# A change to a kernel

A Trainium2 kernel in raw Bass. Each change is traced through the code before it is run; then its result is given, and at the end why.

## The inputs

From the reference program:

~~~python
D_MODEL = 1024
BATCH = 1
SEQ = 1024
DEPTH = 1
HEAD_DIM = 128
ATTN_GROUPS = ((128, 1), (512, 4), (2048, 16))
N_GROUPS = 3
HEADS_PER_GROUP = 4
ATTN_QKV_W = N_GROUPS * HEADS_PER_GROUP * HEAD_DIM
ATTN_OUT = HEADS_PER_GROUP * HEAD_DIM
CONV_CH = 512
CONV_WIDTH = 31
N_MEM = 256
N_XHEADS = 4
XATTN_W = N_XHEADS * HEAD_DIM
N_BRANCH = 3
D_FF = 2816
FFN_CONV_WIDTH = 3
N_BUCKETS = 32
MAX_DISTANCE = 2048
N_REL_HEADS = N_GROUPS * HEADS_PER_GROUP
RMS_EPS = 1e-6
LN_EPS = 1e-5
N_IN = 3 * ATTN_QKV_W + 2 * CONV_CH + XATTN_W + N_BRANCH * D_MODEL
IN_SPLITS = (ATTN_QKV_W, 2 * ATTN_QKV_W, 3 * ATTN_QKV_W,
             3 * ATTN_QKV_W + CONV_CH, 3 * ATTN_QKV_W + 2 * CONV_CH,
             3 * ATTN_QKV_W + 2 * CONV_CH + XATTN_W)
kernel_name = "hybrid_gated_dilated_conformer_block"
_drawn_inputs = setup_inputs
def setup_inputs(seed: int = 0) -> dict:
    key = jax.random.key(seed)
    ks = iter(jax.random.split(key, 32))
    nrm = lambda shape, scale: scale * jax.random.normal(next(ks), shape, jnp.float32)
    L = DEPTH
    return {
        "x": nrm((BATCH, SEQ, D_MODEL), 1.0),
        "mem": nrm((BATCH, N_MEM, D_MODEL), 1.0),
        "rel_bias_table": nrm((N_BUCKETS, N_REL_HEADS), 0.2),
        "attn_norm_w": 1.0 + nrm((L, D_MODEL), 0.02),
        "w_in": nrm((L, D_MODEL, N_IN), D_MODEL ** -0.5),
        "b_gate": nrm((L, N_BRANCH * D_MODEL), 0.02),
        "q_norm_w": 1.0 + nrm((L, N_GROUPS, HEAD_DIM), 0.02),
        "k_norm_w": 1.0 + nrm((L, N_GROUPS, HEAD_DIM), 0.02),
        "w_attn_o": nrm((L, ATTN_OUT, D_MODEL), ATTN_OUT ** -0.5),
        "conv_dw_w": nrm((L, CONV_WIDTH, CONV_CH), CONV_WIDTH ** -0.5),
        "conv_dw_b": nrm((L, CONV_CH), 0.02),
        "conv_ln_w": 1.0 + nrm((L, CONV_CH), 0.02),
        "conv_ln_b": nrm((L, CONV_CH), 0.02),
        "w_conv_o": nrm((L, CONV_CH, D_MODEL), CONV_CH ** -0.5),
        "mem_norm_w": 1.0 + nrm((L, D_MODEL), 0.02),
        "w_mem_kv": nrm((L, D_MODEL, 2 * XATTN_W), D_MODEL ** -0.5),
        "xq_norm_w": 1.0 + nrm((L, HEAD_DIM), 0.02),
        "xk_norm_w": 1.0 + nrm((L, HEAD_DIM), 0.02),
        "w_cross_o": nrm((L, XATTN_W, D_MODEL), XATTN_W ** -0.5),
        "w_out": nrm((L, D_MODEL, D_MODEL), D_MODEL ** -0.5),
        "ffn_norm_w": 1.0 + nrm((L, D_MODEL), 0.02),
        "w_up": nrm((L, D_MODEL, 2 * D_FF), D_MODEL ** -0.5),
        "ffn_conv_w": nrm((L, FFN_CONV_WIDTH, 2 * D_FF), FFN_CONV_WIDTH ** -0.5),
        "ffn_conv_b": nrm((L, 2 * D_FF), 0.02),
        "w_down": nrm((L, D_FF, D_MODEL), D_FF ** -0.5),
    }
def setup_inputs(seed=0):
    import zlib
    import numpy as np
    out = dict(_drawn_inputs(seed))
    spreads = {}
    factors = {'rel_bias_table': 4.21,
     'attn_norm_w': 6.904,
     'b_gate': 8.0,
     'q_norm_w': 8.0,
     'k_norm_w': 8.0,
     'conv_dw_b': 22.068,
     'conv_ln_w': 33.485,
     'conv_ln_b': 35.491,
     'mem_norm_w': 8.0,
     'xq_norm_w': 8.0,
     'xk_norm_w': 8.0,
     'ffn_norm_w': 15.25,
     'ffn_conv_b': 15.006}
    for name, (base, spread) in spreads.items():
        noise = np.random.default_rng([zlib.crc32(name.encode()), seed]).standard_normal(out[name].shape)
        drawn = base * np.exp(spread * noise) if base else spread * noise
        out[name] = __import__('jax').numpy.asarray(drawn.astype(out[name].dtype))
    for name, factor in factors.items():
        out[name] = (out[name] * factor).astype(out[name].dtype)
    return out
~~~

## The kernel

This version passes the check below. Parts that the changes do not touch are left out, as marked.

~~~python
import math
from contextlib import ExitStack
import numpy as np
import concourse.bass as bass
from concourse import mybir
F32 = mybir.dt.float32
F32R = mybir.dt.float32r
ALU = mybir.AluOpType
ACT = mybir.ActivationFunctionType
AX = mybir.AxisListType
P = 128
S = 1024
D = 1024
NT = S // P
# ... lines 15 to 18 left out
NG = 3
# ... lines 20 to 25 left out
N_MEM = 256
MT = N_MEM // P
# ... lines 28 to 85 left out
def build(nc, x, mem, rel_bias_table, attn_norm_w, w_in, b_gate, q_norm_w, k_norm_w, w_attn_o, conv_dw_w,
# ... lines 87 to 93 left out
    with ctx:
# ... lines 95 to 99 left out
        whi = at("whi", RING * slot_bytes, [RING, CW], F32R)
        wlo = at("wlo", 2 * RING * slot_bytes, [RING, CW], F32R)
        ACTS = 3 * RING * slot_bytes
        act_hi = at("act_hi", ACTS, [KT, S], F32R)
        act_lo = at("act_lo", ACTS + KT * S * 4, [KT, S], F32R)
        SMALL = ACTS + 2 * KT * S * 4
        ident = at("ident", SMALL, [P])
        mirror_sb = at("mirror_sb", SMALL + 512, [P])
        vecs = at("vecs", SMALL + 1024, [NVECS])
        STATS = SMALL + 1024 + (NVECS * 4 + 31) // 32 * 32
        sumsq = at("sumsq", STATS, [NT])
        meansq = at("meansq", STATS + 32, [NT])
        rstd = at("rstd", STATS + 64, [2, NT])
        minus_half = at("minus_half", STATS + 128, [NT])
        softstat = at("softstat", STATS + 160, [4, 2, NH])
        recip_l = at("recip_l", STATS + 288, [2, NH])
        moments = at("moments", STATS + 320, [2, 8])
        ln_sums = at("ln_sums", STATS + 384, [6])
        row_stats = at("row_stats", STATS + 416, [3, NT + MT])
        row_sumsq, row_meansq, row_scale = (row_stats[:, i, :] for i in range(3))
        FREE = (STATS + 536 + 511) // 512 * 512
        psum = ctx.enter_context(nc.psum_tensor("psum", [P, 8, CW], F32))
        def banks(b, n=2):
            return psum[:, b:b + n, :].rearrange("p b c -> p (b c)")
        bias_lines = nc.dram_tensor("bias_lines", (NG, NH, LINE), F32).ap()
        group_out = [nc.dram_tensor(f"group_out{g}", (S, NH * HD + 2 * NH), F32).ap() for g in range(NG)]
        h_dram = nc.dram_tensor("h_scratch", (S, D), F32).ap()
        def sem(name):
            return ctx.enter_context(nc.semaphore(name))
        w_loaded = [sem(f"w_loaded{p}") for p in range(RING)]
        w_hi = sem("w_hi")
        w_lo = [sem("w_lo_even"), sem("w_lo_odd")]
        w_freed = sem("w_freed")
        def load_slot(sp, turn, pos, src):
            if not (isinstance(turn, int) and turn == 0):
                sp.wait_ge(w_lo[pos % 2], 4 * (turn - 1) + pos // 2 + 1)
            sp.dma_start(stage[:, pos, :], src).then_inc(w_loaded[pos], 16)
        def split_hi(act, turn, pos):
            act.wait_ge(w_loaded[pos], 16 * (turn + 1))
            if not (isinstance(turn, int) and turn == 0):
                act.wait_ge(w_freed, RING * (turn - 1) + pos + 1)
            nc.scalar.copy(whi[:, pos, :], stage[:, pos, :]).then_inc(w_hi, 1)
        def split_lo(dve, turn, pos):
            dve.wait_ge(w_hi, RING * turn + pos + 1)
            nc.vector.tensor_tensor(wlo[:, pos, :], stage[:, pos, :], whi[:, pos, :].bitcast(F32),
                              ALU.subtract).then_inc(w_lo[pos % 2], 1)
        def wait_slot(pe, turn, pos):
            pe.wait_ge(w_lo[pos % 2], 4 * turn + pos // 2 + 1)
        def splits_act(act, turn, first=0, end=RING):
            for pos in range(first, end):
                split_hi(act, turn, pos)
        def splits_dve(dve, turn, first=0, end=RING):
            for pos in range(first, end):
                split_lo(dve, turn, pos)
        def piece(w, k, col):
            return w[k * P:(k + 1) * P, col:col + CW]
        sources = []
        for col in (0, CW):
            sources.append([piece(w_mem_kv, k, col) for k in range(KT)])
        for g in range(NG):
            for col in (COL_K, COL_V, COL_Q):
                sources.append([piece(w_in, k, col + g * CW) for k in range(KT)])
        for col in (COL_GLU, COL_VAL, COL_XQ):
            sources.append([piece(w_in, k, col) for k in range(KT)])
        for b, gate in enumerate((2, 1, 0)):
            pieces = []
            for j in range(2):
                pieces += [piece(w_in, k, COL_GATE + gate * D + j * CW) for k in range(KT)]
                pieces += [piece(w_branch_o[b], k, j * CW) for k in range(FT)]
            sources += [pieces[i * RING:(i + 1) * RING] for i in range(3)]
        for j in range(2):
            sources.append([piece(w_out, k, j * CW) for k in range(KT)])
        def load_turns(sp, first, last):
            for turn in range(first, last):
                for pos in range(RING):
                    load_slot(sp, turn, pos, sources[turn][pos])
        def three(pe, dst, lhs, rhs, first, last):
            nc.tensor.matmul(dst, lhs[1], rhs[0], start=first, stop=False, skip_group_check=True)
            nc.tensor.matmul(dst, lhs[0], rhs[1], start=False, stop=False, skip_group_check=True)
            return nc.tensor.matmul(dst, lhs[0], rhs[0], start=False, stop=last, skip_group_check=True)
# ... lines 180 to 193 stand in the diff
            for k in range(KT):
                if first:
                    wait_slot(pe, turn, k)
                mm = three(pe, psum[:, gemm_bank(index), :], lhs(k), (whi[:, k, :], wlo[:, k, :]), k == 0, k == KT - 1)
                if last:
                    mm.then_inc(w_freed, 1)
                elif k == KT - 1:
                    mm.then_inc(gemm_done, 1)
                if between:
                    between(k)
        def wait_gemm(eng, index):
            if index < 2 * MT:
                chunk, last = index // MT, index % MT == MT - 1
            else:
                chunk, last = 2 + (index - 2 * MT) // NT, (index - 2 * MT) % NT == NT - 1
            if chunk < BASE_GLU // RING:
                turn = chunk
            elif chunk == BASE_GLU // RING:
                turn = BASE_CROSS // RING
            else:
                turn = BASE_WOUT // RING + chunk - BASE_GLU // RING - 1
            if last:
                eng.wait_ge(w_freed, RING * (turn + 1))
            else:
                eng.wait_ge(gemm_done, index + 1 - chunk)
        def act_tile(tokens):
            return lambda k: (act_hi[:, k, tokens], act_lo[:, k, tokens])
        def group_tile(g, t):
            def pick(a, k):
                if g == 0:
                    return a[:, k, t * P:(t + 1) * P]
                if g == 1:
                    r, b = t // 2, t % 2
                    return a[:, k, r + b * 4 * P:r + (b + 1) * 4 * P - 3:4]
                return a[:, k, t:t + 8 * P - 7:8]
            return lambda k: (pick(act_hi, k), pick(act_lo, k))
        row_ss = sem("row_ss")
        row_ms = sem("row_ms")
        row_rstd = sem("row_rstd")
        row_scaled = sem("row_scaled")
        row_tr = sem("row_tr")
        row_hi = sem("row_hi")
        row_lo = sem("row_lo")
        class Rows:
            def __init__(self, before, rows, junk, tiles, batch, wcol, hi, lo, stat=0, banks=lambda b: (4, 5, 6, 7)):
                self.rows, self.junk, self.tiles, self.batch, self.wcol = rows, junk, tiles, batch, wcol
                self.hi, self.lo, self.stat, self.banks = hi, lo, stat, banks
                self.tile0 = before.tile0 + before.tiles if before else 0
                self.batch0 = before.batch0 + before.tiles // before.batch if before else 0
                self.bank0 = before.bank0 + before.tiles // before.batch * KT if before else 0
            def bank(self, b, k):
                return self.banks(b)[k % 4]
        def rows_act_squares(act, r, which, ready):
            for t in which:
                ready(act, t)
                if r.tile0 + t >= 1:
                    act.wait_ge(row_ss, r.tile0 + t)
                nc.scalar.activation(r.junk[:], r.rows[:, t, :], ACT.Square,
                                     accum_out=row_sumsq[:, r.stat + t:r.stat + t + 1]).then_inc(row_ss, 1)
        def rows_pool(pool, r, b):
            s = slice(r.stat + b * r.batch, r.stat + (b + 1) * r.batch)
            pool.wait_ge(row_ss, r.tile0 + (b + 1) * r.batch)
            nc.gpsimd.tensor_scalar(row_meansq[:, s], row_sumsq[:, s], 1.0 / D, RMS_EPS, ALU.mult,
                                    ALU.add).then_inc(row_ms, 1)
            pool.wait_ge(row_ms, r.batch0 + b + 1)
            nc.gpsimd.tensor_tensor(row_scale[:, s], row_meansq[:, s], minus_half[:, 0:r.batch],
                                    ALU.pow).then_inc(row_rstd, 1)
        def rows_dve_scale(dve, r, b):
            dve.wait_ge(row_rstd, r.batch0 + b + 1)
            for t in range(b * r.batch, (b + 1) * r.batch):
                nc.vector.tensor_scalar(r.rows[:, t, :], r.rows[:, t, :], row_scale[:, r.stat + t:r.stat + t + 1],
                                        None, ALU.mult).then_inc(row_scaled, 1)
        def rows_pe_bank(pe, r, b, k):
            n = r.bank0 + b * KT + k
            if n >= 4:
                pe.wait_ge(row_lo, n - 3)
            if r.bank(b, k) < 2:
                pe.wait_ge(gemm_freed, io + 2 * NT)
            for i in range(r.batch):
                mm = nc.tensor.transpose(psum[:, r.bank(b, k), i * P:(i + 1) * P],
# ... lines 274 to 291 left out
        mem_rows = at("mem_rows", FREE + 4096, [MT, D])
# ... lines 293 to 304 left out
        MEM_KV = [("mk_hi", [NH, N_MEM]), ("mk_lo", [NH, N_MEM]), ("mv_hi", [MT, CW]), ("mv_lo", [MT, CW])]
        new_kv = [at("new_" + name, FREE + 74752 + i * 4096, shape, F32R) for i, (name, shape) in enumerate(MEM_KV)]
        kv_dram = [nc.dram_tensor(name, [P] + shape, F32).ap() for name, shape in MEM_KV]
        mr = Rows(None, mem_rows, x_junk, MT, MT, V_MEM_NORM, mem_hi, mem_lo, NT)
# ... lines 309 to 343 left out
        hn_sq = sem("hn_sq")
        hn_ss = sem("hn_ss")
# ... lines 346 to 349 left out
        hn_lo = sem("hn_lo")
# ... lines 351 to 360 left out
        o_read = sem("o_read")
# ... lines 362 to 369 left out
        def norm_act_square(act, n, index, sq):
# ... lines 371 to 373 left out
            nc.scalar.activation(sq[:], psum[:, gemm_bank(index), :], ACT.Square).then_inc(hn_sq, 1)
# ... lines 375 to 385 left out
        def norm_dve_scale(dve, n, index, qn):
# ... lines 387 to 389 left out
            nc.vector.tensor_tensor(qn[:].rearrange("p (h d) -> p h d", h=NH),
                                    psum[:, gemm_bank(index), :].rearrange("p (h d) -> p h d", h=NH),
                                    rstd[:, n % 2, 0:NH].unsqueeze(2).to_broadcast([P, NH, HD]),
                                    ALU.mult).then_inc(gemm_freed, 1)
        def norm_pe(pe, n, index, qn):
            pe.wait_ge(gemm_freed, index + 1)
            if n >= 1:
                pe.wait_ge(hn_lo, n)
            for h in range(NH):
                tr = nc.tensor.transpose(psum[:, norm_bank(n), h * HD:(h + 1) * HD], qn[:, h * HD:(h + 1) * HD], ident[:])
            tr.then_inc(hn_tr, 1)
        def norm_heads(n):
            return psum[:, norm_bank(n), :].rearrange("p (h t) -> p h t", h=NH)
# ... lines 403 to 407 left out
        def norm_dve_lo(dve, n, wcol, hi, lo):
            dve.wait_ge(hn_hi, n + 1)
            nc.vector.scalar_tensor_tensor(lo, norm_heads(n), vecs[:, wcol:wcol + 1], hi.bitcast(F32), ALU.mult,
                                           ALU.subtract).then_inc(hn_lo, 1)
        def values_hi(act, n, index, hi):
            wait_gemm(act, index)
            nc.scalar.copy(hi, psum[:, gemm_bank(index), :]).then_inc(v_hi_done, 1)
        def values_lo(dve, n, index, hi, lo):
            dve.wait_ge(v_hi_done, n + 1)
            nc.vector.tensor_tensor(lo, psum[:, gemm_bank(index), :], hi.bitcast(F32), ALU.subtract).then_inc(gemm_freed, 1)
        mem_tiles = [lambda k, t=t: (mem_hi[:, k, t * P:(t + 1) * P], mem_lo[:, k, t * P:(t + 1) * P])
                     for t in range(MT)]
        def key_cols(a, t):
            return a[:, :, t * P:(t + 1) * P]
        def memory_stage():
# ... lines 423 to 438 left out
            def scalar(act):
                rows_act_squares(act, mr, range(MT), lambda e, t: e.wait_ge(mem_loaded, 16))
# ... lines 441 to 449 left out
                for k in range(KT):
                    if k == 4:
                        values_hi(act, 0, MT, new_kv[2][:, 0, :])
# ... lines 453 to 458 left out
                values_hi(act, 1, MT + 1, new_kv[2][:, 1, :])
# ... lines 460 to 466 left out
            def vector(dve):
# ... lines 468 to 492 left out
                values_lo(dve, 0, MT, new_kv[2][:, 0, :], new_kv[3][:, 0, :])
# ... lines 494 to 497 left out
                values_lo(dve, 1, MT + 1, new_kv[2][:, 1, :], new_kv[3][:, 1, :])
                copy_line(2)
                rows_dve_scale(dve, xr, 1)
            def tensor(pe):
                pe.wait_ge(ident_loaded, 16)
                pe.wait_ge(row_scaled, MT)
# ... lines 504 to 536 left out
                token_gemm(pe, MT, 1, mem_tiles[0], True, False, lambda k: between_values(0, k))
                bias_line(1)
                token_gemm(pe, MT + 1, 1, mem_tiles[1], False, True, lambda k: between_values(1, k))
# ... lines 540 to 547 left out
        mv = [at("mv_hi", FREE + 40960, [MT, CW], F32R), at("mv_lo", FREE + 45056, [MT, CW], F32R)]
# ... lines 549 to 596 left out
        class Tile:
            def __init__(self, kind, g, t, i):
                self.kind, self.g, self.t = kind, g, t
                self.index = 2 * MT + i
                self.turn = BASE_CROSS // RING if kind == "X" else BASE_ATT // RING + i // NT
                self.n = MT + 2 * NT * g + (NT if kind == "Q" else 0) + t
                self.v = MT + NT * g + t
                self.a = NT * g + t
                self.prev = kind == "Q" and (t > 0 if g == 0 else t % 2 == 1 if g == 1 else False)
# ... lines 606 to 609 left out
                self.paired = kind == "Q"
                self.low_bank = 6 if kind == "Q" and g == NG - 1 else gemm_bank(self.index)
                self.narrow = kind == "Q" and self.width == P
                self.sq, self.qn, self.qT, self.sc, self.pt = (
                    (x_sq, x_qn, x_qT, x_sc, x_pt) if kind == "X" else (sq, qn, qT, sc, pt))
        tiles = []
        for g in range(NG):
            for kind in "KVQ":
                tiles += [Tile(kind, g, t, len(tiles) + t) for t in range(NT)]
        tiles += [Tile("X", NG, t, len(tiles) + t) for t in range(NT)]
        N_TILES = len(tiles)
        NARROW = [tl.a for tl in tiles if tl.narrow]
        assert tiles[NT - 1].index == 2 * MT + NT - 1
        A_Q = NG * NT
        A_ALL = A_Q + NT
        GROUP_TILES = range(0, N_TILES - NT)
        CROSS_TILES = range(N_TILES - NT, N_TILES)
        def tile_of(part, i, kinds):
            return tiles[i] if i in part and tiles[i].kind in kinds else None
# ... lines 629 to 637 left out
        def pair_bank(tl, h):
            return psum[:, tl.low_bank if h < 2 else 7, h % 2 * 2 * P:(h % 2 + 1) * 2 * P].rearrange(
                "p (z d) -> p z d", z=2)
        def pair_parts(tl):
            halves = (psum[:, b, :].rearrange("p (h z d) -> p h z d", h=2, z=2) for b in (tl.low_bank, 7))
            return [(half[:, :, 0, :], half[:, :, 1, :]) for half in halves]
        def two(pe, dst, one, both, other, first, last):
            nc.tensor.matmul(dst, one, both, start=first, stop=False, skip_group_check=True)
            return nc.tensor.matmul(dst[:, 0, :], other, both[:, 0, :], start=False, stop=last, skip_group_check=True)
# ... lines 647 to 658 left out
        def feature_half(pe, bank, slots, acts, f, half, first, last, done, between=None):
            for k, s in enumerate(slots):
                turn, pos = s // RING, s % RING
                if first:
                    wait_slot(pe, turn, pos)
                mm = three(pe, psum[:, bank + half, :],
                           (whi[:, pos, f * P:(f + 1) * P], wlo[:, pos, f * P:(f + 1) * P]),
                           (acts[0][:, k, half * CW:(half + 1) * CW], acts[1][:, k, half * CW:(half + 1) * CW]),
                           k == 0, k == len(slots) - 1)
                if last:
                    mm.then_inc(w_freed, 1)
                elif half == 1 and k == len(slots) - 1:
                    mm.then_inc(done, 1)
                if between:
                    between(k)
        def wait_feature(eng, done, n):
            chunk, gate = n // 4, done is gate_done
            if n % 4 < 3:
                eng.wait_ge(done, n + 1 - chunk)
            elif chunk == 0:
                eng.wait_ge(w_freed, BASE_GLU + (1 if gate else 2) * RING)
            else:
                b, j = (chunk - 1) // 2, (chunk - 1) % 2
                eng.wait_ge(w_freed, BASE_BRANCH + b * SLOTS_BRANCH + j * 12 + (8 if gate else 12))
        act_pair = (act_hi, act_lo)
        def gate_features(pe, before, slots, step=None, start=0):
            for f in range(start, 4):
                n = before + f
                if n >= 2:
                    pe.wait_ge(sig_done, n - 1)
                for half in range(2):
                    feature_half(pe, n % 2 * 2, slots, act_pair, f, half, f == 0 and half == 0,
                                 f == 3 and half == 1, gate_done,
                                 step and (lambda k, base=(2 * f + half) * KT: step(base + k)))
        def value_features(pe, before, slots, acts):
            for f in range(4):
                n = before + f
                if n >= 2:
                    pe.wait_ge(prod_done, n - 1)
                for half in range(2):
                    feature_half(pe, 4 + n % 2 * 2, slots, acts, f, half, f == 0 and half == 0,
                                 f == 3 and half == 1, val_done)
        PAD = CONV_W - 1
        u = at("u", FREE + 65536, [FT, S + 32])
        acc = at("acc", FREE + 65536 + FT * (S + 32) * 4, [S])
        pad_set = sem("pad_set")
        conv_done = sem("conv_done")
        turn_glu = BASE_GLU // RING
        glu_slots = range(BASE_GLU, BASE_GLU + RING)
        def conv_weight(f, tap):
            return vecs[:, V_DW + f * CONV_W + tap:V_DW + f * CONV_W + tap + 1]
        acc_odd = at("acc_odd", FREE + 65536 + FT * (S + 32) * 4 + 4096, [S])
        conv_taps = [[(f, tap) for tap in reversed(range(CONV_W))] for f in range(FT)]
        def in_turn(a, b):
            return [step for pair in zip(a, b) for step in pair]
        HEAD = 7
        REST = CONV_W - HEAD
        conv_list = (conv_taps[0][:HEAD] + in_turn(conv_taps[0][HEAD:], conv_taps[1][:REST])
                     + in_turn(conv_taps[1][REST:], conv_taps[2][:HEAD]) + in_turn(conv_taps[2][HEAD:], conv_taps[3][:REST])
                     + conv_taps[3][REST:])
        N_CONV = len(conv_list)
        assert sorted(conv_list) == sorted(sum(conv_taps, []))
        conv_sum = [acc[:], acc_odd[:], acc[:], acc_odd[:]]
        def conv_step(dve, n):
            f, tap = conv_list[n]
            w, total, src = conv_weight(f, tap), conv_sum[f], u[:, f, tap:tap + S]
            if tap < CONV_W - 1 and (f, tap + 1) in conv_list:
                dve.wait_ge(conv_done, conv_list.index((f, tap + 1)) + 1)
            if tap == CONV_W - 1:
                dve.wait_ge(pad_set, 1)
                dve.wait_ge(prod_done, f + 1)
                if f == 1:
                    dve.wait_ge(sig_done, 3)
                if f >= 2:
                    dve.wait_ge(conv_done, conv_list.index((f - 2, 0)) + 1)
                step = nc.vector.tensor_scalar(total, src, w, vecs[:, V_DW_B + f:V_DW_B + f + 1], ALU.mult, ALU.add)
            else:
                step = nc.vector.scalar_tensor_tensor(u[:, f, 0:S] if tap == 0 else total, src, w, total,
                                                      ALU.mult, ALU.add)
            step.then_inc(conv_done, 1)
        conv_steps = iter(range(N_CONV))
# ... lines 740 to 746 stand in the diff
                    tl = tiles[i]
                    if i == NT // 2:
# ... lines 749 to 760 stand in the diff
                        between = lambda k: None if k % 2 else rows_pe_bank(pe, xr, 1, (i - 2) * 4 + k // 2)
                    token_gemm(pe, tl.index, tl.turn, tl.lhs, tl.t == 0, tl.last, between)
                    if tl.kind == "V" and tl.t == 0:
                        pe.wait_ge(bias_loaded, 16 * (tl.g + 1))
                        if tl.g >= 1:
                            pe.wait_ge(s_read, NT * tl.g)
                        for j in range(2):
                            mm = nc.tensor.matmul(psum[:, 3 + j, :], mirror_sb[:],
                                                  hankel[:, 2 * j:2 * j + 2, :].rearrange("p h c -> p (h c)"),
                                                  start=True, stop=True)
# ... lines 771 to 780 stand in the diff
                    filler(j)
                tl = tile_of(part, i - 1, "KQX")
# ... lines 783 to 791 stand in the diff
                    pe.wait_ge(hn_lo, tl.n + 1)
                    if tl.kind == "Q":
                        if tl.a >= 1:
                            pe.wait_ge(s_read, tl.a)
                        if tl.t == 0:
                            pe.wait_ge(bias_ready, tl.g + 1)
                        c0 = (tl.t - tl.prev) * P
                        keys = [k[:, :, c0:c0 + tl.width] for k in kT]
                    else:
                        if tl.t == 0:
                            pe.wait_ge(s_read, tl.a)
                            pe.wait_ge(kv_loaded, 16 * 4)
                            pe.wait_ge(prod_done, FT)
                        else:
                            pe.wait_ge(p_done, tl.a)
                        keys = [k[:] for k in mkT]
                    for h in range(NH):
                        dst = banks(3)[:, h * 2 * P:(h + 1) * 2 * P]
                        if tl.narrow:
                            mm = two(pe, dst.rearrange("p (z d) -> p z d", z=2), tl.qT[0][:, h, :],
                                     k_both[:, :, h, c0:c0 + P], tl.qT[1][:, h, :], True, True)
                        else:
                            mm = three(pe, dst[:, 0:tl.width], (tl.qT[0][:, h, :], tl.qT[1][:, h, :]),
                                       (keys[0][:, h, :], keys[1][:, h, :]), True, True)
                    mm.then_inc(s_done, 1)
                tl = tile_of(part, i - 3, "QX")
                if tl:
                    if tl.kind == "Q":
                        pe.wait_ge(p_done, tl.a + 1)
                    else:
                        pe.wait_ge(p_scaled, tl.t + 1)
                    if tl.a >= 1:
                        pe.wait_ge(pt_lo_done, tl.a)
                    for h in range(NH):
                        for kt in range(tl.width // P):
                            c = (h * tl.width // P + kt) * P
                            tr = nc.tensor.transpose(banks(5)[:, c:c + P], tl.sc[:, h, kt * P:(kt + 1) * P], ident[:])
                    tr.then_inc(tp_done, 1)
                tl = tile_of(part, i - 4, "QX")
                if tl:
                    pe.wait_ge(pt_lo_done, tl.a + 1)
                    if tl.kind == "X" and tl.t:
# ... lines 834 to 839 stand in the diff
                            probs = [half[:, c:c + P] for half in tl.pt]
                            ends = j == 0, j == tl.width // P - 1
                            if tl.paired:
                                dst = pair_bank(tl, h)
                                mm = two(pe, dst, probs[0], v_both[:, :, tl.t - tl.prev + j, h * HD:(h + 1) * HD],
                                         probs[1], *ends)
                                continue
                            if tl.kind == "Q":
                                vals = [half[:, tl.t - tl.prev + j, h * HD:(h + 1) * HD] for half in vT]
                                lhs, rhs = probs, vals
                            else:
                                vals = [half[:, j, h * HD:(h + 1) * HD] for half in mv]
                                lhs, rhs = vals, probs
                            mm = three(pe, psum[:, 7, h * HD:(h + 1) * HD], lhs, rhs, *ends)
                    mm.then_inc(o_done, 1)
        def tiles_act(act, part, at_tail):
            first, end = part[0], part[-1] + 1
            for i in range(first, end + 5):
                tl = tile_of(part, i, "KVQX")
                if tl:
                    if 2 <= i <= 3:
                        rows_act_hi(act, xr, 1, range(4 * i - 8, 4 * i - 4))
                    if tl.last:
                        splits_act(act, tl.turn + 1, 0, RING - 1)
                    if tl.kind == "V":
                        if tl.t == 0 and tl.g:
                            act.wait_ge(o_done, tl.a)
                        values_hi(act, tl.v, tl.index, vT[0][:, tl.t, :])
                    else:
                        norm_act_square(act, tl.n, tl.index, tl.sq)
                    if tl.last:
                        splits_act(act, tl.turn + 1, RING - 1)
                tl = tile_of(part, i - 1, "K")
                if tl:
                    free = (s_done, NT * tl.g if tl.t else NT * (tl.g - 1) + 2) if tl.g else None
                    norm_act_hi(act, tl.n, V_KNORM + tl.g, key_cols(kT[0], tl.t), free)
                tl = tile_of(part, i - 1, "QX")
                if tl:
                    norm_act_hi(act, tl.n, tl.qcol, tl.qT[0][:], (s_done, tl.a) if tl.a else None)
                tl = tile_of(part, i - 2, "QX")
                if tl:
                    act.wait_ge(m_done, tl.a + 1)
                    src = tl.sc
                    if tl.kind == "X":
                        act.wait_ge(tp_done, tl.a)
                        src = heads_scores
                    for h in range(NH):
                        e = nc.scalar.activation(tl.sc[:, h, 0:tl.width], src[:, h, 0:tl.width], ACT.Exp,
                                                 bias=softstat[:, tl.a % 4, 1, h:h + 1],
                                                 accum_out=softstat[:, tl.a % 4, 0, h:h + 1])
                    e.then_inc(p_done, 1)
                tl = tile_of(part, i - 3, "QX")
                if tl:
                    act.wait_ge(tp_done, tl.a + 1)
                    if tl.a >= 1:
                        act.wait_ge(o_done, tl.a)
                    c = NH * tl.width
                    nc.scalar.copy(tl.pt[0][:, 0:c], banks(5)[:, 0:c]).then_inc(pt_hi_done, 1)
                tl = tile_of(part, i - 2, "X")
                if tl:
                    act.wait_ge(l_recip, tl.t + 1)
                    for h in range(NH):
                        e = nc.scalar.activation(tl.sc[:, h, :], tl.sc[:, h, :], ACT.Copy,
                                                 scale=recip_l[:, tl.a % 2, h:h + 1])
                    e.then_inc(p_scaled, 1)
                tl = tile_of(part, i - 5, "Q")
                if tl:
                    act.wait_ge(o_read, 2 * tl.a + 2)
                    dst = rows_of(tl)
                    act.dma_start(dst[:, 0:CW], ob[:, tl.t % 2, :]).then_inc(o_stored[tl.t % 2], 16)
                    act.dma_start(dst[:, CW:], softstat[:, tl.a % 4, :, :].rearrange(
                        "p a h -> p (a h)")).then_inc(o_stored[tl.t % 2], 16)
                tl = tile_of(part, i - 4, "Q")
                if tl:
                    act.wait_ge(o_done, tl.a + 1)
                    if tl.a >= 2:
                        act.wait_ge(o_stored[tl.a % 2], per_tile * (tl.a // 2))
                    for b, (main, _) in enumerate(pair_parts(tl)):
                        copied = nc.scalar.copy(pair_dst(tl)[:, 2 * b:2 * b + 2, :], main)
                    copied.then_inc(o_read, 1)
                tl = tile_of(part, i - 4, "X")
# ... lines 921 to 925 left out
                if i == end + 2:
                    at_tail()
        def tiles_pool(pool, part):
            for tl in (tiles[i] for i in part):
                if tl.kind != "V":
                    norm_pool(pool, tl.n)
        def tiles_dve(dve, part, free_time):
            first, end = part[0], part[-1] + 1
            for i in range(first, end + 4):
                tl = tile_of(part, i, "KVQX")
                if tl:
# ... lines 937 to 940 left out
                    if tl.kind == "V":
# ... lines 942 to 946 left out
                    if tl.kind == "V" and tl.t == 1:
# ... lines 948 to 950 left out
                tl = tile_of(part, i - 1, "K")
                if tl:
                    norm_dve_lo(dve, tl.n, V_KNORM + tl.g, key_cols(kT[0], tl.t), key_cols(kT[1], tl.t))
                tl = tile_of(part, i - 1, "QX")
                if tl:
                    norm_dve_lo(dve, tl.n, tl.qcol, tl.qT[0][:], tl.qT[1][:])
                tl = tile_of(part, i - 2, "QX")
                if tl:
# ... lines 959 to 962 left out
                    if tl.kind == "Q":
# ... lines 964 to 977 left out
                tl = tile_of(part, i, "KQX")
# ... lines 979 to 981 left out
                tl = tile_of(part, i - 2, "X")
# ... lines 983 to 985 left out
                tl = tile_of(part, i - 3, "QX")
# ... lines 987 to 991 left out
                tl = tile_of(part, i - 4, "Q")
                if tl:
                    dve.wait_ge(o_read, 2 * tl.a + 1)
# ... lines 995 to 997 left out
                    total.then_inc(o_read, 1)
                free_time()
                tl = tile_of(part, i - 4, "X")
# ... lines 1001 to 1005 left out
                tl = tile_of(part, i, "KVQ")
# ... lines 1007 to 1015 left out
        def attention_stage():
            def sync(sp):
# ... lines 1018 to 1043 left out
                sp.wait_ge(hn_lo, MT)
                sp.wait_ge(gemm_freed, 2 * MT)
# ... lines 1046 to 1059 left out
            def tensor(pe):
                def glu_gates(j):
                    feature_half(pe, j // 2 * 2, glu_slots, act_pair, j // 2, j % 2, j == 0, False, gate_done)
                tiles_pe(pe, GROUP_TILES, glu_gates)
            def scalar(act):
# ... lines 1065 to 1067 left out
                tiles_act(act, GROUP_TILES, first_sigmoid)
            def gpsimd(pool):
                tiles_pool(pool, GROUP_TILES)
            def vector(dve):
                tiles_dve(dve, GROUP_TILES, lambda: None)
            return sync, tensor, scalar, gpsimd, vector
        def glu_stage():
# ... lines 1075 to 1080 left out
            def tensor(pe):
                gate_features(pe, 0, glu_slots, start=2)
                pe.wait_ge(o_read, 2 * A_Q)
# ... lines 1084 to 1324 left out
        def branch_stage(b, gate):
# ... lines 1326 to 1356 left out
            def gate_sigmoid(act, f):
# ... lines 1358 to 1361 left out
                elif b == 0 and f < 4:
# ... lines 1363 to 1441 left out
        io = 2 * MT + N_TILES
# ... lines 1443 to 1547 left out
        def t_dve_sum(dve, i, q):
# ... lines 1549 to 1556 left out
            elif i == 2:
# ... lines 1558 to 1561 left out
            elif i == 3:
# ... lines 1563 to 1596 left out
        def up_slot(i, part, ahead=False):
            return u_next[part][:, i - 1] if ahead else (u_hi, u_lo)[part][:, i - 1]
        def up_act_hi(act, U, half_U, par, i, ahead=False):
# ... lines 1600 to 1607 left out
            elif not first:
# ... lines 1609 to 1614 left out
        def up_dve_sum(dve, U, half_U, par, s):
# ... lines 1616 to 1623 left out
            elif s == 1:
                dve.wait_ge(up_sum, 4 * U + 1)
                ins = nc.vector.tensor_tensor(u_sums[:, 1], u_sums[:, 0], up_block(par, 1), ALU.subtract)
            elif s == 2:
# ... lines 1628 to 1737 left out
        def w_out_stage():
# ... lines 1739 to 1771 left out
            def scalar(act):
# ... lines 1773 to 1777 left out
                for t in range(NT):
# ... lines 1779 to 1782 left out
                    act.wait_ge(gemm_freed, io + NT + t + 1)
# ... lines 1784 to 1792 left out
            def vector(dve):
# ... lines 1794 to 1796 left out
                def first_pairs(step):
# ... lines 1798 to 1800 left out
                    elif step in (4, 5, 6, 7):
                        for i in ((1, 2), (6, 7), (5, 3), (4,))[step - 4]:
                            up_dve_lo(dve, 0, 0, i)
                    elif step in (NT, NT + 1):
# ... lines 1805 to 1807 left out
                for j in range(2):
                    for t in range(NT):
# ... lines 1810 to 1818 left out
                        nc.vector.tensor_tensor(h_rows[:, t, cols], psum[:, n % 2, :], h_rows[:, t, cols],
                                                ALU.add).then_inc(gemm_freed, 1)
# ... lines 1821 to 1830 left out
        DOWN_ORDER = (2, 1, 7, 6, 4, 5, 3)
# ... lines 1832 to 1870 left out
        def a_sum(dve, step):
# ... lines 1872 to 1878 left out
            elif p == 6:
# ... lines 1880 to 1882 left out
            elif p == 5:
# ... lines 1884 to 1913 left out
        def up_stage():
# ... lines 1915 to 1932 left out
            def tensor(pe):
                pe.wait_ge(gemm_freed, io + 2 * NT - 1)
                pe.wait_ge(row_lo, hr.bank0 + 3)
                up_pe_1(pe, 0, 0)
                pe.wait_ge(gemm_freed, io + 2 * NT)
# ... lines 1938 to 2070 left out
        def down_stage():
# ... lines 2072 to 2141 left out
            def quadrant(q):
                r, c = divmod(q - 1, 2)
# ... lines 2144 to 2147 left out
            PRODUCT = {2: (BANKS_E, True, None, 1), 1: (BANKS_A, True, None, 1), 7: (BANKS_E, True, 0, 4),
# ... lines 2149 to 2177 left out
            def vector(dve):
                def add_product(n):
# ... lines 2180 to 2182 left out
                    for t in range(4):
# ... lines 2184 to 2187 left out
                        earlier = [m for m in range(n) if PRODUCT[DOWN_ORDER[m]][3] == q]
                        if earlier:
                            dve.wait_ge(out_ready, 4 * earlier[-1] + t + 1)
# ... lines 2191 to 2243 left out
~~~

## The check

Each version is built for the chip and then run in the instruction-level simulator with its race detector on. The run must end, and the outputs must be finite and agree with the reference within bounds. A version can fail by a data race, a semaphore race, a deadlock, NaN or inf, wrong values, a read of memory that it has not written, or a refusal by the build. The simulator fills memory that was never written with NaN and refuses most reads of bytes that still belong to an earlier tile. The race detector takes semaphore waits and drains, with what follows from them, as order. Queue order serves between TensorE's matmuls and transposes, except in the row-tile case below; on another engine it does not order a compute instruction's write after an earlier compute instruction's read, whatever the distance. It also counts as data races, when nothing orders them, two engines on one PSUM bank and 32-partition quadrant, reads included; two matmuls from different row tiles of one tiling mode into one bank and quadrant; and two Pool instructions in which different Q7 cores both read or both write the same 16 partitions, the cores being counted from each operand's start partition. A wait on an engine's compute instruction covers its earlier compute instructions. Most reads of SBUF or PSUM bytes last written under another tensor's name are refused, padding included.

## Change 1, to the kernel above

~~~diff
--- before.py
+++ after.py
@@ -180,14 +180,15 @@
         gemm_done = sem("gemm_done")
         gemm_freed = sem("gemm_freed")
         def in_turn_of_three(i):
-            return i < 3 * NT * NG
+            g, pos = divmod(i, 3 * NT)
+            return 0 <= g < NG - 1 and pos >= 2 * NT or 0 < g < NG and pos < 4
         def gemm_bank(index):
             i = index - 2 * MT
-            return (i) % 3 if i >= 0 and in_turn_of_three(i) else index % 2
+            return (i + 2) % 3 if in_turn_of_three(i) else index % 2
         def norm_bank(n):
             g, t = divmod(n - MT, 2 * NT)
             i = 3 * NT * g + t + (NT if t >= NT else 0)
-            return (i + 2) % 3 if n >= MT and in_turn_of_three(i) else 2
+            return (i + 4) % 3 if in_turn_of_three(i + 1) else 2
         def token_gemm(pe, index, turn, lhs, first, last, between=None):
             if index >= 2:
                 pe.wait_ge(gemm_freed, index - 1)
@@ -740,7 +741,25 @@
         def conv(dve, count):
             for _, n in zip(range(count), conv_steps):
                 conv_step(dve, n)
+        bank_waits = {}
+        bank_user = {2: (hn_lo, MT)}
+        def use_bank(what, i, b, freed):
+            if b in bank_user:
+                bank_waits[what, i] = bank_user[b]
+            bank_user[b] = freed
+        for i in range(3 * NT * NG + 4):
+            if i < 3 * NT * NG:
+                use_bank("gemm", i, gemm_bank(tiles[i].index), (gemm_freed, tiles[i].index + 1))
+            tl = tile_of(GROUP_TILES, i - 1, "KQ")
+            if tl:
+                use_bank("norm", i - 1, norm_bank(tl.n), (hn_lo, tl.n + 1))
+            tl = tile_of(GROUP_TILES, i - 4, "Q")
+            if tl:
+                use_bank("out", i - 4, tl.low_bank, (o_read, 2 * tl.a + 2))
         def tiles_pe(pe, part, filler):
+            def wait_bank(what, i):
+                if (what, i) in bank_waits:
+                    pe.wait_ge(*bank_waits[what, i])
             first, end = part[0], part[-1] + 1
             for i in range(first, end + 4):
                 if i < end:
@@ -749,12 +768,7 @@
                         pe.wait_ge(row_lo, xr.bank0 + 2 * KT)
                     if tl.kind == "X" and tl.t == 0:
                         pe.wait_ge(sig_done, FT - 1)
-                    if in_turn_of_three(i):
-                        other = tiles[i - 2] if i >= 2 else None
-                        if other and other.kind != "V":
-                            pe.wait_ge(hn_lo, other.n + 1)
-                        elif tile_of(part, i - 6, "Q"):
-                            pe.wait_ge(o_read, 2 * tiles[i - 6].a + 2)
+                    wait_bank("gemm", i)
                     between = None
                     if 2 <= i <= 3:
                         pe.wait_ge(row_scaled, xr.tile0 + NT)
@@ -771,10 +785,7 @@
                         mm.then_inc(bias_flipped, 1)
                 else:
                     j = i - end
-                    if in_turn_of_three(end - 1):
-                        if j < 2:
-                            pe.wait_ge(hn_lo, tiles[end - 2 + j].n + 1)
-                    elif j == 2:
+                    if j == 2:
                         pe.wait_ge(hn_lo, tiles[end - 1].n + 1)
                     if j == 3:
                         pe.wait_ge(p_done, tiles[end - 1].a + 1)
@@ -783,9 +794,7 @@
                 if tl:
                     if tl.kind == "X" and tl.t == 0:
                         pe.wait_ge(sig_done, FT)
-                    earlier = tile_of(part, i - 5, "QX")
-                    if earlier and earlier.paired and earlier.low_bank < 3:
-                        pe.wait_ge(o_read, 2 * earlier.a + 2)
+                    wait_bank("norm", i - 1)
                     norm_pe(pe, tl.n, tl.index, tl.qn)
                 tl = tile_of(part, i - 2, "QX")
                 if tl:
@@ -834,6 +843,7 @@
                         pe.wait_ge(b_lo, tl.t)
                     elif tl.a >= 1:
                         pe.wait_ge(o_read, 2 * tl.a)
+                    wait_bank("out", i - 4)
                     for h in range(NH):
                         for j in range(tl.width // P):
                             c = (h * tl.width // P + j) * P
~~~

### Trace

1. The hunks, in order.
   - `in_turn_of_three` narrows from all i < 72 to some windows. `gemm_bank` becomes `(i + 2) % 3` inside a window and `index % 2` outside. `norm_bank` becomes `(i + 4) % 3` when i+1 is in a window, else 2. These touch PSUM banks 0 to 2.
   - A build-time table `bank_waits` is added, which simulates the order gemm, norm, out. Its semaphores are `gemm_freed`, `hn_lo` and `o_read`.
   - The explicit gemm wait becomes `wait_bank("gemm", i)`.
   - The tail loses its `j < 2` waits and keeps `j == 2`.
   - The norm wait on `earlier` becomes `wait_bank("norm", i - 1)`.
   - A `wait_bank("out", i - 4)` is added.

2. Windows. NT=8, so a group has 24 tiles: K 0-7, V 8-15, Q 16-23. The predicate holds for i = 16..27 and 40..51. Memory indices give i = -4..-1, where divmod yields g = -1 and both clauses are false, so the bank is `index % 2`. Cross tiles (i ≥ 72) have g ≥ 3, also false. For memory norms n = 0 and 1, i = -2 and -1, so i+1 is -1 and 0: false, bank 2. Cross norms have i+1 ≥ 73: bank 2. Memory and cross tiles therefore keep their old banks.

3. Does the table's order match the real PE order? `tiles_pe` at step i issues gemm i, norm i-1, scores (banks 3, 4), transposes (5, 6), then out i-4. The table makes its `use_bank` calls as gemm, norm, out. The kinds agree: norm for "KQ", out for "Q". Each call waits for the bank's latest user, and that user waited for the one before it, so the chain is complete.

4. First trips. Gemm 0 has index 4 and bank 0, with no table entry. `token_gemm` waits `gemm_freed >= 3`, which covers memory gemm index 2, the last gemm in bank 0. Gemm 1 uses bank 1 and waits 4, covering index 3. Norm 0 uses bank 2, whose seed is `(hn_lo, MT)`, the end of the last memory norm. Gemm 2 is now bank 0 and waits `gemm_freed >= 5`, which is gemm 0. Norm 1 is bank 2 and waits for norm 0 on `hn_lo`.

5. Entry to the window. Gemm 14 is bank 0 and gemm 15 is bank 1. Gemm 16 is 18%3 = 0; index 20 waits `gemm_freed >= 19`, so gemm 14 is read. Gemm 17 is bank 1, after gemm 15. Norm 16 is 20%3 = 2; bank 2 was last used by norm 7, with n = 9, giving `hn_lo >= 10`. Gemm 18 is bank 2 and waits for norm 16, `hn_lo >= 11`. Norm 17 is bank 0, last used by gemm 16, now freed. Gemm 19 is bank 0 and waits for norm 17.

6. Middle trips with outputs. `low_bank` of Q tile 16 is `gemm_bank` = 0. At step 20, gemm 20 is bank 1, norm 19 is bank 2, and out 16 is bank 0. The last user of bank 0 is gemm 19, and norm 19 has already waited for that tile's `gemm_freed`. At step 21, gemm 21 is bank 2 after norm 19 (`hn_lo`); norm 20 is 24%3 = 0 and waits for out 16, a=0, `o_read >= 2`; out 17 is bank 1 after gemm 20. Gemm 22 is bank 0 and waits for norm 20. The three banks turn without overlap.

7. Exit of the window, where the pattern changes.
   - Step 24: gemm 24 bank 2, norm 23 bank 0, out 20 bank 1.
   - Step 25: gemm 25 bank 0 (after norm 23), norm 24 bank 1 (after out 20, `o_read >= 10`), out 21 bank 2.
   - Step 26: gemm 26 bank 1, norm 25 bank 2, out 22 bank 0.
   - Step 27: gemm 27 bank 2, norm 26 bank 0 (after out 22), out 23 bank 1 (after gemm 26).
   - Step 28: gemm 28 has index 32, bank 0, after norm 26 on `hn_lo`. Norm 27 has i+1 = 28, outside, so bank 2, shared with gemm 27; `norm_pe` waits `gemm_freed` of that tile first.
   - Step 29: gemm 29 is bank 1, last used by out 23 (a=7), so `o_read >= 16`.
   Steps 52 and 53 repeat this with a=15.

8. Can a new wait deadlock? Gemm 29 needs out 23 read. ACT copies it in its iteration 27, behind the square of tile 27, the norm of 26, the exp of 25 where that is Q (it is K, so none) and later parts, all fed by PE steps ≤ 27. DVE follows ACT through `o_read` in its own iteration 27. Norm 24 at step 25 needs out 20, read in iteration 24, fed by PE steps ≤ 24. Gemm 27 needs `hn_lo` of K tile 25, whose ACT half waits `s_done >= 8`; score 23 is issued at PE step 25. No cycle appears in the printed lines.

9. Do the chosen semaphores mean the bank is fully read? For V, `values_lo` increments `gemm_freed` after `v_hi_done`, so ACT's read is earlier. For K and Q the scale on DVE depends on `rstd`, derived from ACT's squares; part of that chain is in lines left out and unchanged. `hn_lo` follows `hn_hi`. `o_read` gains one from ACT, then one from DVE, which waits `2 * tl.a + 1`; the next out waits for `2 * tl.a`, so counts cannot be met by other increments. `gemm_freed` and `hn_lo` come from DVE in tile order.

10. Group 2. Q tiles 64..71 have `low_bank` 6, gemm banks 0/1, norm bank 2. Their width-128 transposes use 512 columns from bank 5, so bank 6 is only the output's. The table makes out 65 wait for out 64, the same value as the printed `o_read` wait.

11. Tail, where waits were removed. Filler j=0 writes bank 0, last used by gemm 70; norm 70 at step 71 already waited for its `gemm_freed`. j=1 writes bank 1, last used by gemm 71; norm 71 at step 72 waited for it. j=2 writes bank 2, last used by norm 71, and `pe.wait_ge(hn_lo, tiles[end - 1].n + 1)` now runs for this part. j=3 writes bank 3 after the `p_done` wait, untouched. So the dropped `hn_lo` waits for j < 2 guarded norms that no longer occupy banks 0 and 1.

12. Cross part. Keys with i ≥ 72 are absent, so `wait_bank` adds nothing; the old code added nothing either, since cross tiles are not `paired` and lay outside the window. `j == 2` remains as before there.

13. Did removed waits protect SBUF? They delayed only PE. `norm_pe` still waits `hn_lo >= n`, `qT` is guarded by `s_done`, `kT` by `free`, and `vT` by `o_done`. Guards for `qn` and `sq` partly sit in lines left out, and they belong to the consumers. The build-level names `i` and `tl` are assigned after `tile_of` exists, and the printed functions bind their own.

14. Weighing. No fault was found. The riskiest new access is gemm 29 (and 53) returning to bank 1 straight after the last paired output; the table entry `(o_read, 2 * tl.a + 2)` closes it. The tail fillers are closed by `norm_pe`'s `gemm_freed` wait and the `j == 2` line. The forecast is a pass, with small doubt left to the omitted lines.

Verdict before the run: it passes the check (chance of passing: 91 in 100).

### Result

The version passed the check.

## Why change 1 passed

A near version failed with a data race:

~~~text
PsumBankConflict: PSUM bank conflict (core 0): PE WRITE(psum) and the earlier Activation READ(psum) both use PSUM bank 2, partitions 0-31, and nothing orders them: the earlier instruction is Activation instruction #32 and engine PE is only synchronized with Activation instructions through #25.
Prior Instruction I-9959 : ACT Activation wait:S[hn_ss]>=1 out=[dt.float32@mem_sq_79_set:[[512, 128], [1, 512]]] in=[dt.float32@psum_set+1024:[[4096, 128], [1, 512]], 0, 1, 0] func=ActivationFunctionType.Square  update:S[hn_sq]++1
[cut]
~~~

From that version to this one:

~~~diff
--- before.py
+++ after.py
@@ -182,5 +182,5 @@
         def in_turn_of_three(i):
             g, pos = divmod(i, 3 * NT)
-            return g < NG - 1 and pos >= 2 * NT or 0 < g < NG and pos < 4
+            return 0 <= g < NG - 1 and pos >= 2 * NT or 0 < g < NG and pos < 4
         def gemm_bank(index):
             i = index - 2 * MT
~~~

The sharpest spot is `return 0 <= g < NG - 1 and pos >= 2 * NT or 0 < g < NG and pos < 4`, evaluated on the memory tiles. Their indices 0 to 3 give i = -4 to -1, and `divmod` by 24 gives g = -1 with pos 20 to 23. With `0 <= g` the predicate is false, so the gemms take banks 0, 1, 0, 1, and both memory norms take bank 2.

Without `0 <= g`, the near version's predicate is true there. `(i + 2) % 3` then puts the gemms in banks 1, 2, 0, 1. Norm 0 stays in bank 2, because (-2 + 4) % 3 = 2, and so does norm 1.

The message's Square reads `psum_set+1024`, which is 1024 / 512 = bank 2, into `mem_sq`, after `hn_ss` >= 1. That fits the square of memory gemm 1. The PE writer is not named. It is likely norm 0's transposes, which wait only for `gemm_freed` >= 1; norm 1's wait for 2.

The deciding rule is that two engines on one bank and quadrant need an order. The message shows it, and the Trainium skill's PSUM page calls such a collision a hardware error.

For later tiles, `bank_waits` records each bank's last user in PE issue order, and gemm 29 waits `o_read` >= 16.

The trace in hindsight. The forecast was right. Step 2 decided it: negative i gives g = -1, both clauses are false, and the memory tiles keep their old banks. That is the exact spot where the near version fails, although step 14 names gemm 29 as riskiest.



Recounted: the windows 16..27 and 40..51, `hn_lo` >= 10 for norm 16, `o_read` >= 10 for norm 24, and 34 for out 65.

Step 9 leaned on left-out lines for the `rstd` chain, step 10 for the tile width of group 2, and step 13 for the `qn` and `sq` guards. The pass settles these doubts for the simulator.

To carry over. When a change derives PSUM banks from a tile number through `divmod`, evaluate the predicate at the negative numbers of an earlier stage as well, and check that no two users of one bank are left without a wait.
